# A change to a kernel

A Trainium2 kernel in raw Bass. Each change is traced through the code before it is run; then its result is given, and at the end why.

## The inputs

From the reference program:

~~~python
D_MODEL = 1024
BATCH = 1
SEQ = 256
DEPTH = 1
MEM_LEN = 256
HEAD_DIM = 64
LRU_WIDTH = D_MODEL // 2
LRU_BLOCKS = 8
LRU_BLOCK_W = LRU_WIDTH // LRU_BLOCKS
CONV_W = 4
LRU_C = 8.0
MOBA_HEADS = 4
MOBA_WIDTH = MOBA_HEADS * HEAD_DIM
MOBA_BLOCK = 256
MOBA_TOPK = 3
Q_CHUNK = 128
MEM_HEADS = 4
MEM_WIDTH = MEM_HEADS * HEAD_DIM
MIX_WIDTH = LRU_WIDTH + MOBA_WIDTH + MEM_WIDTH
IN_WIDTH = 2 * LRU_WIDTH + 3 * MOBA_WIDTH + MEM_WIDTH
D_FF = ((8 * D_MODEL // 3 + 127) // 128) * 128
NORM_EPS = 1e-6
DEPTH_2 = 2
CHUNK = 64
Q_BLOCK = 128
EPS = 1e-6
MAX_OFFSET = 4096
HG_HEADS = 4
HG_DK = 128
HG_DV = 128
HG_WIDTH = HG_HEADS * HG_DV
MLA_HEADS = 8
MLA_NOPE = 64
MLA_ROPE = 32
MLA_V = 64
MLA_Q_LORA = 384
MLA_KV_LORA = 256
MLA_DQK = MLA_NOPE + MLA_ROPE
MLA_WIDTH = MLA_HEADS * MLA_V
ROPE_BASE = 10000.0
N_EXPERTS = 16
N_GROUPS = 4
EXPERTS_PER_GROUP = N_EXPERTS // N_GROUPS
TOPK_GROUPS = 1
TOP_K = 2
D_EXPERT = 512
IN_COLS = int(sum(IN_SIZES))
_drawn_inputs = setup_inputs
def setup_inputs(seed=0):
    out = dict(first_inputs(seed))
    for name, value in second_inputs(seed + 1).items():
        if name != "x":
            out[name + "_2"] = value
    return out
def setup_inputs(seed=0):
    import zlib
    import numpy as np
    out = dict(_drawn_inputs(seed))
    spreads = {}
    factors = {'ffn1_norm': 3.167,
     'mix_norm': 4.784,
     'mem_norm': 8.0,
     'lru_a_b': 27.211,
     'lru_x_b': 21.348,
     'moba_q_norm': 6.528,
     'moba_k_norm': 4.124,
     'mem_q_norm': 5.165,
     'mem_k_norm': 8.0,
     'ffn2_norm': 3.191,
     'norm1_g_2': 4.068,
     'hg_lb_logits_2': 4.631,
     'hg_norm_g_2': 29.069,
     'q_norm_g_2': 21.704,
     'kv_norm_g_2': 19.268,
     'final_g_2': 8.724,
     'lru_conv_b': 3.359,
     'norm2_g_2': 8.0,
     'router_bias_2': 8.0}
    for name, (base, spread) in spreads.items():
        noise = np.random.default_rng([zlib.crc32(name.encode()), seed]).standard_normal(out[name].shape)
        drawn = base * np.exp(spread * noise) if base else spread * noise
        out[name] = __import__('jax').numpy.asarray(drawn.astype(out[name].dtype))
    for name, factor in factors.items():
        out[name] = (out[name] * factor).astype(out[name].dtype)
    return out
~~~

## The kernel

This version passes the check below. Parts that the changes do not touch are left out, as marked.

~~~python
from contextlib import ExitStack
import numpy as np
import concourse.bass as bass
from concourse import mybir
F32 = mybir.dt.float32
F32R = mybir.dt.float32r
I32 = mybir.dt.int32
U8 = mybir.dt.uint8
ALU = mybir.AluOpType
ACT = mybir.ActivationFunctionType
AX = mybir.AxisListType
P = 128
SEQ = 256
T = SEQ // P
D = 1024
KC = D // P
# ... lines 17 to 23 left out
HGH, DK = 4, 128
# ... lines 25 to 27 left out
NE, NG, EPG, DE = 16, 4, 4, 512
CHUNK = 64
FB = 256
RING = 6
TILE = 2048
LEVELS = [1, 2, 4, 8, 16, 32, 64, 128]
NEG = -1.0e30
MISC = QL + KVL + ROPE
MISC_AT = (0, FB, MISC - FB)
ADA = 6 * D
ADA_LOOP, ADA_EDGE = 1280, 512
ADA_OPS = 6 * KC
ARENA = 27200
PICKS = T * SEQ + P
# ... lines 42 to 52 stand in the diff
    if kind == "down":
        return 3 * n - 1 if c == n - 1 else 3 * c + 4
    off = {"gate": 0, "up": 1}[kind]
    return off if c == 0 else 3 * c - 1 + off
def build(nc, a):
    ctx = ExitStack()
    with ctx:
        def sb(name, shape, dt=F32):
            return ctx.enter_context(nc.sbuf_tensor("sb_" + name, shape, dt))
        def sem(name):
            return ctx.enter_context(nc.semaphore(name))
        bank = [ctx.enter_context(nc.psum_tensor(f"bank{i}", [P, 512], F32)) for i in range(8)]
        x = sb("x", [P, T, D])
        hT_at = nc.sbuf_base
# ... lines 67 to 93 left out
        ranks = sb("ranks", [P, 3, NE])
        rank = ranks[:, 0, :]
# ... lines 96 to 105 left out
        def view(at, *shape):
            n = int(np.prod(shape))
            assert at + n <= ARENA, (at, shape)
            v = arena[:, at:at + n]
            if len(shape) == 2:
                v = v.rearrange("p (a b) -> p a b", b=shape[1])
            if len(shape) == 3:
                v = v.rearrange("p (a b c) -> p a b c", b=shape[1], c=shape[2])
            if len(shape) == 4:
                v = v.rearrange("p (a b c d) -> p a b c d", b=shape[1], c=shape[2], d=shape[3])
            return v
# ... lines 117 to 189 left out
        tail_hi = rounded("tail_hi", 4096, 2, TILE)
        T_BANK, P_BANK = bank[6:8], (bank[0], bank[2])
        merged = view(16960, T, D)
        diag = view(19008, KC, P)
        oa = view(8192, T, 512)
        oa_sq = view(9216, 1024)
        h_full = tuple(z[:, :, :].rearrange("p a b -> p (a b)").rearrange("p (k s) -> p k s", k=4) for z in (small_a, small_b))
        scr = small_b[:, :, :].rearrange("p a b -> p (a b)")
        hgate = xn[:, 0, :].rearrange("p (h s) -> p h s", h=HGH)
        vh = xn[:, 1, :].rearrange("p (t c) -> p t c", t=T)
        cb = view(0, NE, SEQ)
        sel = view(4096, NE, P)
        ep = view(6144, HGH * SEQ)
        combT = view(7168, SEQ)[0:NE, :]
# ... lines 204 to 210 stand in the diff
        own_off = view(7441, 1)
        own_rank = view(7442, 1)
        above = view(7456, NE)
        turned_order = view(7472, NE)
        order_i = view(7488, 2, NE).bitcast(I32)
        comb = view(7520, T, NE)
        combT_sparse = view(7552, SEQ)[0:NE, :]
        moe_hi = rounded("moe_hi", 10240, 3, TILE)
        xw_parts = (rounded("xw_hi", 25120, KC, P), rounded("xw_lo", 26144, KC, P))
        xn_parts = (rounded("xn_hi", 14336, T, D), rounded("xn_lo", 16384, T, D))
        ye_parts = rounded("ye_parts", 16384, 2, D)
        ahead = (view(8192, TILE), view(10240, TILE), view(12288, TILE), xn[:, :, :].rearrange("p t d -> p (t d)"))
        put = rounded("put", 18432, SEQ)
        ye_half = view(16384, 512)
        ye_quarter = view(16384, SEQ)
        put_narrow = view(18432, SEQ)
# ... lines 227 to 229 left out
        rt = dist[:, :, :].rearrange("p t (a b) -> p (t a) b", b=T * NE)
        slot_no = view(24064, T * NE)
        before = view(24096, P)
        slot_row = view(24224, PICKS)
        pick_own = view(24224, T, P)
        off_f = view(24880, 2, NE)
        own = view(24912, T * NE)
        own2 = view(24944, 3, T)
        fin = level_mask[:, :, :].rearrange("p a b -> p (a b)")
        sel_r = over("sel_r", hT_at, NE, P)
        hid, hidT_hi, hidT_lo = small_a[:, 1, :], hid_hi[:, 0, :], hid_hi[:, 1, :]
        hidT_half, hidT_quarter = small_b[:, 0, 0:SEQ], small_b[:, 0, 0:P]
        def slots_of(e):
            return P if e in WIDE else QUART if e in QUARTER else HALF
# ... lines 244 to 250 stand in the diff
        rows, row_loads = {}, []
        def param(tile, name, ap, n):
            at = sum(v[2] for v in rows.values() if v[0] == tile)
            rows[name] = (tile, at, n)
            row_loads.append((tile, at, n, ap))
        def by_row(ap):
            return ap.rearrange("a (r c) -> (a r) c", c=P)
        param(0, "ffn1", by_row(a["ffn1_norm"]), 8)
        param(0, "mix", by_row(a["mix_norm"]), 8)
        param(0, "mem", by_row(a["mem_norm"]), 8)
        param(0, "ffn2", by_row(a["ffn2_norm"]), 8)
        param(0, "n1", by_row(a["norm1_g_2"]), 16)
        param(0, "n2", by_row(a["norm2_g_2"]), 16)
        param(0, "qn", by_row(a["q_norm_g_2"]), 6)
# ... lines 265 to 368 left out
        SLOT_COUNTS = dict(
            act=(("xg_act", KC // 2), ("moe_hi", 12 * len(WIDE)), ("pick_own", NE - 1),
                 ("wide_in", len(WIDE)), ("narrow_in", len(NARROW)), ("m_silu", NE), ("m_hid_hi", NE), ("ye_hi", NE), ("pos_out", NE // 2)),
            pe=(("gathered", KC), ("pos_turned", 2), ("pos_bc", NE // 2), ("w_psum", NE), ("m_hidT", NE), ("scattered", NE), ("put_round", len(QUARTER))),
            v=(("xg_dve", KC // 2), ("moe_lo", 6 * len(WIDE)), ("wide_lo", len(WIDE)), ("posT", 4), ("w_slot", NE),
               ("m_prod", NE), ("m_hid_lo", len(WIDE)), ("put", NE), ("ye_lo", len(WIDE))))
# ... lines 375 to 382 left out
        def wide_tile(kind, e):
            return 6 * WIDE.index(e) + FIRST.index(kind)
# ... lines 385 to 404 left out
        def _(sp):
# ... lines 406 to 423 left out
            for entry in stream:
# ... lines 425 to 428 left out
                if len(entry) == 4:
# ... lines 430 to 448 left out
                    def expert_at(p, i=0):
                        return sp.value_load(order_i[0:1, 0, bass.ds(TURN * i + p, 1)], min_val=0, max_val=NE - 1)
# ... lines 451 to 459 left out
                    def turn(first, before_, i=0):
                        for p in range(first, first + TURN):
# ... lines 462 to 465 left out
                    with sp.Fori(0, (NE - 4) // TURN - 1) as i:
                        turn(2 + TURN, expert_at(1 + TURN, i), i)
# ... lines 468 to 489 left out
                def step(i, c, first=False):
                    if pos or not first:
                        load(pos + ffn_pos(n, "gate", c), gate(i, c), i)
                    load(pos + ffn_pos(n, "up", c), up(i, c), i)
                    if not first:
# ... lines 495 to 501 left out
                with sp.Fori(0, turns) as i:
# ... lines 503 to 515 left out
        def _(pool):
            done = [0]
            def link(ins):
                done[0] += 1
                ins.then_inc(s["pool_chain"], 1)
                pool.wait_ge(s["pool_chain"], done[0])
# ... lines 522 to 525 left out
            pool.affine_select(out=ident[:, :], in_=ident[:, :], compare_op=ALU.not_equal, fill=1.0,
                               base=0, pattern=[[-1, P]], channel_multiplier=1).then_inc(s["ident"], 1)
            pool.dma_start(pos_i[:, :], a["positions_2"].rearrange("a (t p) -> p (a t)", p=P),
                           allow_slow_non_contiguous=True).then_inc(s["small_loads"], 16)
            for t in range(T):
                ins = pool.iota(dist[:, t, :], [[-1, SEQ]], base=t * P, channel_multiplier=1,
                                allow_small_or_imprecise_dtypes=True)
            link(ins)
            for t in range(T):
                ins = pool.affine_select(out=dist[:, t, :], in_=dist[:, t, :], compare_op=ALU.is_ge, fill=-NEG,
                                         base=t * P, pattern=[[-1, SEQ]], channel_multiplier=1)
# ... lines 537 to 542 left out
            for n in range(16):
                ins = pool.memset(rope_t[:, 0, 0, n:n + 1], float(inv[n]))
            link(pool.memset(router[:, :, NE:], 0.0))
            for h in range(2):
                pool.dma_start(router[:, 4 * h:4 * h + 4, 0:NE],
                               a["w_router_2"].rearrange("(h p k) e -> h p k e", h=2, p=P)[h]).then_inc(s["small_loads"], 16)
            pool.dma_start(rbias[:, :], a["router_bias_2"].partition_broadcast(P)).then_inc(s["small_loads"], 16)
            pool.wait_ge(s["zeroed"], 2)
            for g, name in ((0, "lru_a_w"), (1, "lru_x_w")):
                for half in range(2):
                    w = lru_w_all[half * HD:(half + 1) * HD, g, :, half * HD:(half + 1) * HD]
                    pool.dma_start(w, a[name][0].rearrange("(c h) i j -> h i c j", h=2)[half]).then_inc(s["small_loads"], 16)
            pool.wait_ge(s["silu"], 2)
            row = dict(channel_multiplier=0, allow_small_or_imprecise_dtypes=True)
            pool.iota(ranks[:, 0, :], [[-1, NE]], base=NE, **row)
            pool.iota(ranks[:, 1, :], [[1, NE]], base=0, **row)
            link(pool.memset(ranks[:, 2, 0:1], float(NE - 1)))
            for column, n in ((half_col, HALF), (quarter_col, QUART)):
# ... lines 561 to 572 stand in the diff
            upper = []
            for n, L in enumerate(LEVELS[:-1]):
                upper.append(level_mask[:, n, :].rearrange("p (m two c) -> p m two c", two=2, c=L)[:, :, 1, :])
                ins = pool.memset(upper[n], 1.0)
            link(ins)
            for n, L in enumerate(LEVELS[:-1]):
                ins = pool.affine_select(out=upper[n], in_=upper[n], compare_op=ALU.is_ge, fill=0.0,
                                         base=0, pattern=[[-2 * L, P // (2 * L)], [0, L]], channel_multiplier=1)
            link(ins)
            for n, L in enumerate(LEVELS[:-1]):
                pool.affine_select(out=upper[n], in_=upper[n], compare_op=ALU.is_ge, fill=0.0,
                                   base=L - 1, pattern=[[2 * L, P // (2 * L)], [0, L]], channel_multiplier=-1)
            link(pool.memset(level_mask[:, 7, :], 0.0))
            pool.affine_select(out=level_mask[:, 7, :], in_=level_mask[:, 7, :], compare_op=ALU.not_equal, fill=1.0,
                               base=0, pattern=[[-1, P]], channel_multiplier=1).then_inc(s["patterns"], 1)
            for l in range(LAYERS):
                pool.wait_ge(s["x"], 16 + 8 * l)
                pool.iota(slot_row, [[1, PICKS]], base=1, channel_multiplier=0, allow_small_or_imprecise_dtypes=True)
                pool.iota(slot_col[:, 0:1], [[0, 1]], base=0, channel_multiplier=1, allow_small_or_imprecise_dtypes=True)
# ... lines 592 to 595 left out
                pool.affine_select(out=before, in_=before, compare_op=ALU.is_ge, fill=0.0, base=-1,
# ... lines 597 to 603 left out
        def _(act):
# ... lines 605 to 648 left out
            def every_token(l):
# ... lines 650 to 662 left out
                with act.Fori(0, NE - 1) as i:
# ... lines 664 to 692 left out
            def ffn(name, n, base, between=None):
# ... lines 694 to 701 left out
                def silu(i, c):
                    p = c % 2
                    act.wait_ge(tiles_used, RING * i + (pos0 + ffn_pos(n, "gate", c) + 1))
                    if base + c >= 2:
                        act.wait_ge(s["hidden"], 2 * i + (base + c - 1))
                    A(small_a[:, p, :], bank[4 + 2 * p][:, :], ACT.Silu).then_inc(s["silu"], 1)
                def hidden(i, c):
                    act.wait_ge(s["product"], 2 * i + (base + c + 1))
                    A(hid_hi[:, c % 2, :], small_a[:, c % 2, :], ACT.Copy).then_inc(s["hid_hi"], 1)
                def step(i, c):
# ... lines 712 to 716 left out
                    silu(i, c)
                split(0, 1)
                silu(0, 0)
# ... lines 720 to 724 left out
                with act.Fori(0, turns) as i:
# ... lines 726 to 729 left out
            def sparse(l):
# ... lines 731 to 733 left out
                def hi(kind, e, i=0):
                    at, j = ring_at(pos0 + tile_of(kind, e)), wide_tile(kind, e)
                    act.wait_ge(ring_full[at % RING], 16 * TURN * i + 16 * (at // RING + 1))
# ... lines 737 to 747 left out
                def window(e, i=0):
                    off = act.value_load(order_i[0:1, 1, bass.ds(TURN * i + e, 1)], min_val=0, max_val=T * SEQ)
                    act.wait_ge(s["w_psum"], TURN * i + (NE * l + e))
                    if e in WIDE:
                        A(pick_own, pick[:, :, bass.ds(off, P)].bitcast(F32), ACT.Copy).then_inc(s["pick_own"], 1)
                        A(xw_parts[0][:, :, :], xg[:, :, bass.ds(off, P)], ACT.Copy)
                        A(xw_wide, xg[:, :, bass.ds(off, P)], ACT.Copy).then_inc(s["wide_in"], 1)
                    else:
                        n = slots_of(e)
                        A(pick_own.rearrange("p t (a s) -> p t a s", s=n),
                          pick[:, :, bass.ds(off, n)].bitcast(F32).unsqueeze(2).broadcast_to([P, T, P // n, n]),
                          ACT.Copy).then_inc(s["pick_own"], 1)
                        A(input_of(e), xg[:, :, bass.ds(off, n)], ACT.Copy).then_inc(s["narrow_in"], 1)
                def silu(e, i=0):
                    n = 4 * slots_of(e)
                    consumed("g1", e, i)
                    if e:
                        act.wait_ge(s["m_prod"], TURN * i + (NE * l + e))
                    A(small_a[:, 0, 0:n], bank[4][:, 0:n], ACT.Silu).then_inc(s["m_silu"], 1)
                def hid_high(e, i=0):
                    act.wait_ge(s["m_hidT"], TURN * i + (NE * l + e + 1))
                    if e in WIDE:
                        A(hidT_hi, bank[4][:, :], ACT.Copy).then_inc(s["m_hid_hi"], 1)
                    else:
                        A(hidT_quarter if e in QUARTER else hidT_half, bank[4][:, 0:4 * slots_of(e)], ACT.Copy).then_inc(s["m_hid_hi"], 1)
                def ye_high(e, i=0):
                    consumed("d1", e, i)
                    if e:
                        act.wait_ge(s["scattered"], TURN * i + (NE * l + e))
                    if e in WIDE:
                        for half in range(2):
                            ins = A(ye_parts[:, 0, half * 512:(half + 1) * 512], bank[6 + half][:, :], ACT.Copy)
                    elif e in QUARTER:
                        ins = A(ye_quarter, bank[6][:, 0:SEQ], ACT.Copy)
                    else:
                        ins = A(ye_half, bank[6][:, :], ACT.Copy)
                    ins.then_inc(s["ye_hi"], 1)
                def pos_copies(b):
                    for n in range(4):
                        act.wait_ge(s["pos_bc"], 8 * l + 4 * b + n + 1)
                        A(pos_bc[:, 8 * b + 2 * n:8 * b + 2 * n + 2, :], two[n], ACT.Copy).then_inc(s["pos_out"], 1)
                def wide(e, i=0):
                    hi("g0", e, i)
                    ye_high(e - 1, i)
                    hi("g1", e, i)
                    hi("u1", e, i)
                    window(e + 1, i)
                    silu(e, i)
                    hi("d0", e, i)
                    hid_high(e, i)
                def half_behind_wide(e, i=0):
                    hi("d1", e - 1, i)
                    ye_high(e - 1, i)
# ... lines 801 to 806 stand in the diff
                        window(e + 1, i)
                    silu(e, i)
                    if e + 1 in WIDE:
                        hi("u0", e + 1, i)
                    hid_high(e, i)
                for k in (0, 2, 4, 6):
                    expert_input(k)
                act.wait_ge(s["order"], l + 1)
                window(1)
                silu(0)
                hid_high(0)
                ye_high(0)
                pos_copies(0)
                pos_copies(1)
# ... lines 821 to 831 stand in the diff
                act.wait_ge(s[event], run)
                for r in rows_:
                    ins = A(dst[:, r, :], src(r), ACT.Exp, bias=stat[:, 4, r:r + 1], scale=scale,
                            accum_out=stat[:, 5, r:r + 1])
                return ins
            def gain(name, off=0):
                return lambda k: col(name, off + k)
            act.wait_ge(s["zeroed"], 1)
            for tile_, at, n, ap in row_loads[0::3]:
                act.dma_start(prow[at:at + n, tile_, :], ap).then_inc(s["rows_in_hw"], 16)
            for r, name in enumerate(HEAD_GAINS[0:2]):
                for half in range(2):
                    act.dma_start(prow[heads_row + r:heads_row + r + 1, 1, half * HD:(half + 1) * HD],
                                  a[name]).then_inc(s["rows_in_hw"], 16)
# ... lines 846 to 1094 left out
        def _(pe):
# ... lines 1096 to 1103 left out
            QUARTERS = ((0, 0), (0, 1), (1, 0), (1, 1))
# ... lines 1105 to 1156 left out
            def rows_parts(name, l_parts, out, start, stop, half_done=None, by_quarter=False):
                w = (ring_tile(mix_hi(name).unsqueeze(1), 0, 1024), ring_tile(w_lo, ring_at(place[name]), 1024))
                pe.wait_ge(s["mix_lo"], split_no[name] + 1)
                if by_quarter:
                    for t, half in QUARTERS:
# ... lines 1162 to 1166 left out
                        if (t, half) != QUARTERS[-1]:
                            ins.then_inc(s["acc_quarter"], 1)
# ... lines 1169 to 1191 left out
            def rows_product(pos, lhs, out, start, stop, i=0, by_quarter=False):
                landed(pos, i)
                w = slot_view(pos, 1024)
                for t, half in QUARTERS:
# ... lines 1196 to 1199 left out
                    if by_quarter and (t, half) != QUARTERS[-1]:
                        ins.then_inc(s["acc_quarter"], 1)
                ins.then_inc(tiles_used, 1)
            def every_token(l):
# ... lines 1204 to 1214 left out
                def down(e, i=0, first=False, last=False):
                    pe.wait_ge(s[f"full_dve.{l}"], 2 * i + (2 * e + 4))
                    h = small_b[:, :, :].rearrange("p a (b s) -> p (a b) s", b=2)
                    for kh, kind in enumerate(("d0", "d1")):
                        rows_product(pos0 + tile_of(kind, e), h[:, 2 * kh:2 * kh + 2, :], acc, first and kh == 0, last and kh == 1, i)
# ... lines 1220 to 1225 left out
                down(0, first=True)
                rows("u0", 1, bank[6:8], 0)
                gate_up(1)
                with pe.Fori(0, NE - 2) as i:
# ... lines 1230 to 1233 left out
                down(NE - 1, last=True)
            def ffn(name, n, base, turned):
# ... lines 1236 to 1238 left out
                def parts(i, q, kind):
                    pe.wait_ge(s["w_lo"], RING * i + (3 * base + q + 1))
                    return ring_tile(w_hi, q, kind), ring_tile(w_lo, pos0 + q, kind)
                def first(i, c, early=False):
                    p = c % 2
                    if base + c >= 2:
                        pe.wait_ge(s["hidden"], 2 * i + (base + c - 1))
# ... lines 1246 to 1258 left out
                def second(i, c, start=False, stop=False):
                    pe.wait_ge(s["hidden"], 2 * i + (base + c + 1))
                    w = parts(i, 3 * n - 1 if stop else 3 * c + 4, 1024)
                    for t, half in QUARTERS:
                        for kk in range(2):
                            for m, (hp, wp) in enumerate(PARTS):
                                h = hid_parts[hp][:, c % 2, kk * SEQ + t * P:kk * SEQ + (t + 1) * P]
                                ins = mm(acc[2 * t + half][:, :], h, w[wp][:, kk, half * 512:(half + 1) * 512],
                                         start=start and kk == 0 and m == 0, stop=stop and kk == 1 and m == 2)
                        if stop and (t, half) != QUARTERS[-1]:
                            ins.then_inc(s["acc_quarter"], 1)
                    ins.then_inc(tiles_used, 1)
                first(0, 0, early=True)
                j0, turns = loop_shape(n)
                for c in range(1, j0):
                    first(0, c)
                    second(0, c - 1, start=c == 1)
                with pe.Fori(0, turns) as i:
                    for c in (j0, j0 + 1):
                        first(i, c)
# ... lines 1279 to 1285 left out
            def sparse(l):
                pos0 = place[f"moe.{l}"]
                W6 = 6 * len(WIDE)
# ... lines 1289 to 1301 left out
                def whole(kind, e, n, i):
                    landed(pos0 + tile_of(kind, e), i, TURN)
                    return slot_view(pos0 + tile_of(kind, e), n)
                def rows(kind, e, out, kh, i=0):
                    if e not in WIDE:
# ... lines 1307 to 1319 left out
                    pe.wait_ge(s["wide_lo"], i + (len(WIDE) * l + WIDE.index(e) + 1))
# ... lines 1321 to 1326 left out
                def weights(e, i=0):
                    if e:
                        pe.wait_ge(s["pick_own"], TURN * i + ((NE - 1) * l + e))
                        if e - 1 in WIDE:
                            pe.wait_ge(s["m_hid_lo"], i + (len(WIDE) * l + WIDE.index(e - 1) + 1))
                        else:
                            pe.wait_ge(s["m_hid_hi"], TURN * i + (NE * l + e))
                    for t in range(T):
                        if e:
                            ins = mm(bank[4][:, 0:1], pick_own[:, t, :], comb[:, t, bass.ds(TURN * i + e, 1)], start=t == 0, stop=t == T - 1)
                        else:
                            for c in range(2):
                                ins = mm(bank[4][c * HALF:(c + 1) * HALF, 0:1], pick[:, t, 0:HALF].bitcast(F32),
                                         rt[:, 15, t * NE:t * NE + 1], start=t == 0, stop=t == T - 1)
                    ins.then_inc(s["w_psum"], 1)
                def down(e, i=0):
                    pe.wait_ge(s["m_hid_hi"], TURN * i + (NE * l + e + 1))
                    if e not in WIDE:
                        if e in QUARTER:
                            for kh, kind in enumerate(("d0", "d1")):
                                w = whole(kind, e, 1024, i)
                                for kk in range(2):
                                    for c in range(4):
                                        ins = mm(bank[6][c * QUART:(c + 1) * QUART, 0:SEQ],
                                                 hidT_quarter[:, (2 * kh + kk) * QUART:(2 * kh + kk + 1) * QUART],
# ... lines 1352 to 1362 left out
                        return
                    pe.wait_ge(s["m_hid_lo"], i + (len(WIDE) * l + WIDE.index(e) + 1))
                    h = [z.rearrange("p (k s) -> p k s", k=4) for z in (hidT_hi, hidT_lo)]
                    for kh, kind in enumerate(("d0", "d1")):
                        w = parts(kind, e, 1024, i)
                        for kk in range(2):
                            for m, (hp, wp) in enumerate(PARTS):
                                for half in range(2):
                                    ins = mm(bank[6 + half][:, :], h[hp][:, 2 * kh + kk, :], w[wp][:, kk, half * 512:(half + 1) * 512],
                                             start=kh == 0 and kk == 0 and m == 0, stop=kh == 1 and kk == 1 and m == 2)
                        ins.then_inc(tiles_used, 1)
                def scatter(e, i=0, first=False, last=False):
                    pe.wait_ge(s["put"], TURN * i + (NE * l + e + 1))
                    pe.wait_ge(s["ye_hi"], TURN * i + (NE * l + e + 1))
# ... lines 1377 to 1391 stand in the diff
                        return
                    for t in range(T):
                        if e in WIDE:
                            for hl in range(2):
                                for half in range(2):
                                    ins = mm(acc[2 * t + half][:, :], put[:, t * P:(t + 1) * P], ye_parts[:, hl, half * 512:(half + 1) * 512],
                                             start=first and hl == 0, stop=last and hl == 1)
                        else:
                            for c in range(2):
                                ins = mm(acc[2 * t + c][:, :], put_narrow[c * HALF:(c + 1) * HALF, t * P:(t + 1) * P],
                                         ye_half[c * HALF:(c + 1) * HALF, :], start=first, stop=last)
                    ins.then_inc(s["scattered"], 1)
                def turn_hidden(e, i=0):
                    pe.wait_ge(s["m_prod"], TURN * i + (NE * l + e + 1))
                    for j in range(slots_of(e) // QUART):
# ... lines 1407 to 1416 left out
                def gate_up(e, i=0):
                    pe.wait_ge(s["w_slot"], TURN * i + (NE * l + e + 1))
# ... lines 1419 to 1421 left out
                def expert(e, i=0):
                    rows("u0", e, bank[5], 0, i)
                    weights(e, i)
                    down(e - 1, i)
                    gate_up(e, i)
                    scatter(e - 1, i)
                    turn_hidden(e, i)
                gather()
                pe.wait_ge(s["xg_act"], (KC // 2) * l + 1)
                weights(0)
# ... lines 1432 to 1440 left out
                ins.then_inc(s["pos_turned"], 1)
                turn_hidden(0)
                pe.wait_ge(s["posT"], 4 * l + 3)
                for t in range(T):
                    ins = mm(bank[7][:, t * NE:(t + 1) * NE], combT_sparse[:, t * P:(t + 1) * P], turned_order[0:NE, :],
                             start=True, stop=True)
                ins.then_inc(s["pos_turned"], 1)
                down(0)
                spread(0)
                rows("u0", 1, bank[5], 0)
                spread(1)
                pe.wait_ge(s["posT"], 4 * (l + 1))
                weights(1)
                gate_up(1)
# ... lines 1455 to 1463 stand in the diff
                scatter(NE - 1, last=True)
                pe.wait_ge(s["scattered"], NE * (l + 1))
                pe.sem_inc(s["acc_quarter"], 1)
            def ada_sums(l, out):
                pe.wait_ge(s["ada_sum"], ADA_OPS * (l + 1))
                for n, (row, half) in enumerate((4 * q + r, half) for q in range(3) for half in range(2) for r in range(4)):
                    g = 32 * (row % 4)
                    m = 2 * row + half
                    ins = mm(out[g:g + 32, half * FB:(half + 1) * FB], row_pick[:, 12 - row:44 - row], ada_cols(m),
                             start=n < 4, stop=n >= 16, skip_group_check=True)
                ins.then_inc(s["ada_turned"], 1)
            def ada_turn(l, out):
                pe.wait_ge(s["ada_rows"], l + 1)
                pe.wait_ge(s["small_in"], 1)
# ... lines 1478 to 1500 left out
            pe.wait_ge(s["product"], n1)
# ... lines 1502 to 1597 left out
            for l in range(LAYERS):
# ... lines 1599 to 1743 left out
                for n in range(2):
                    rows_parts(f"br_a{n}.{l}", [z[:, 2 * n:2 * n + 2, :] for z in oaT_parts], acc, n == 0, n == 1,
# ... lines 1746 to 1753 left out
                for n in range(4):
                    pe.wait_ge(s["mT_dve"], 4 * l + n + 1)
                    rows_parts(f"w_out{n}.{l}", [z[:, 2 * n:2 * n + 2, :] for z in mT_parts], acc, n == 0, n == 3,
# ... lines 1757 to 1792 left out
                with pe.If(fits_ < 1):
# ... lines 1794 to 1805 left out
                    pe.sem_inc(s["acc_quarter"], 4)
# ... lines 1807 to 1812 left out
        def _(v):
            done = [0]
            def link(ins):
                done[0] += 1
                ins.then_inc(s["dve_chain"], 1)
                v.wait_ge(s["dve_chain"], done[0])
# ... lines 1819 to 1823 left out
            def inverse_root(n, width, meanwhile=None, first=0):
                sums, mean, root, inv, fix = [stat[:, q, first:first + n] for q in (0, 1, 2, 3, 6)]
# ... lines 1826 to 1880 left out
            def every_token(l):
# ... lines 1882 to 1893 left out
                with v.Fori(0, NE - 1) as i:
# ... lines 1895 to 1922 left out
            def ffn_begin(name, base):
                slot = place[name] % RING
                for half in range(2):
                    v.wait_ge(s["w_hi"], 6 * base + half + 1)
# ... lines 1927 to 1929 left out
            def ffn(name, n, base, between=(), behind=KC):
                pos0 = place[name]
                def split(i, q):
                    for half in range(2):
                        v.wait_ge(s["w_hi"], 2 * RING * i + (2 * (3 * base + q) + half + 1))
# ... lines 1935 to 1938 left out
                def product(i, c):
                    p = c % 2
                    v.wait_ge(s["silu"], 2 * i + (base + c + 1))
                    v.wait_ge(tiles_used, RING * i + (pos0 + ffn_pos(n, "up", c) + 1))
                    tt(small_a[:, p, :], small_a[:, p, :], bank[5 + 2 * p][:, :], M).then_inc(s["product"], 1)
                def hidden(i, c):
                    p = c % 2
                    v.wait_ge(s["hid_hi"], 2 * i + (base + c + 1))
# ... lines 1947 to 1965 left out
                def step(i, c, meanwhile=lambda n: None):
# ... lines 1967 to 1969 left out
                    product(i, c - 1)
# ... lines 1971 to 1984 left out
                with v.Fori(0, turns) as i:
# ... lines 1986 to 1989 left out
                product(0, n - 1)
# ... lines 1991 to 1994 left out
            def sparse(l):
                pos0 = place[f"moe.{l}"]
                def lo(kind, e, i=0):
                    slot, j = ring_at(pos0 + tile_of(kind, e)) % RING, wide_tile(kind, e)
                    for half in range(2):
                        v.wait_ge(s["moe_hi"], 12 * i + (12 * len(WIDE) * l + 2 * j + half + 1))
# ... lines 2001 to 2007 left out
                def wide_input(e, i=0):
                    v.wait_ge(s["wide_in"], i + (len(WIDE) * l + WIDE.index(e) + 1))
                    tt(xw_parts[1][:, :, :], xw_wide, xw_parts[0][:, :, :].bitcast(F32), ALU.subtract).then_inc(s["wide_lo"], 1)
                def weights(e, i=0):
                    v.wait_ge(s["w_psum"], TURN * i + (NE * l + e + 1))
                    cp(w_slot, bank[4][:, 0:1]).then_inc(s["w_slot"], 1)
                def product(e, i=0):
                    n = 4 * slots_of(e)
                    v.wait_ge(s["w_slot"], TURN * i + (NE * l + e + 1))
                    v.wait_ge(s["m_silu"], TURN * i + (NE * l + e + 1))
                    v.wait_ge(tiles_used, STEP * i + (pos0 + tile_of("u1", e) + 1))
                    stt(hid[:, 0:n], small_a[:, 0, 0:n], w_slot, bank[5][:, 0:n], M, M).then_inc(s["m_prod"], 1)
                def hid_low(e, i=0):
                    v.wait_ge(s["m_hid_hi"], TURN * i + (NE * l + e + 1))
                    tt(hidT_lo, bank[4][:, :], hidT_hi.bitcast(F32), ALU.subtract).then_inc(s["m_hid_lo"], 1)
                def puts(e, i=0):
                    if e:
                        v.wait_ge(s["scattered"], TURN * i + (NE * l + e))
                    else:
                        v.wait_ge(s["pos_out"], 8 * l + 8)
                    out, slots = (put[:, :], slot_col) if e in WIDE else (put_narrow, quarter_col if e in QUARTER else half_col)
                    ts(out, pos_bc[:, bass.ds(TURN * i + e, 1), :], slots, None, ALU.is_equal).then_inc(s["put"], 1)
                def ye_low(e, i=0):
                    v.wait_ge(s["ye_hi"], TURN * i + (NE * l + e + 1))
                    for half in range(2):
                        c = slice(half * 512, (half + 1) * 512)
                        ins = tt(ye_parts[:, 1, c], bank[6 + half][:, :], ye_parts[:, 0, c].bitcast(F32), ALU.subtract)
                    ins.then_inc(s["ye_lo"], 1)
                def wide(e, i=0):
                    weights(e, i)
                    puts(e - 1, i)
                    lo("g0", e, i)
                    lo("g1", e, i)
                    lo("u1", e, i)
                    product(e, i)
                    lo("d0", e, i)
                    hid_low(e, i)
                def half_behind_wide(e, i=0):
                    weights(e, i)
                    lo("d1", e - 1, i)
# ... lines 2048 to 2053 stand in the diff
                    if e + 1 in WIDE:
                        wide_input(e + 1, i)
                    product(e, i)
                    if e + 1 in WIDE:
                        lo("u0", e + 1, i)
                for k in (1, 3, 5, 7):
                    expert_input(k)
                weights(0)
                order_row(bank[6])
                v.wait_ge(s["routed"], 3 * l + 3)
                cp(sel_r[0:NE, :, :], turned_order[0:NE, :].unsqueeze(2).broadcast_to([NE, NE, P])).then_inc(s["posT"], 1)
                product(0)
                v.wait_ge(s["pos_turned"], 3 * l + 2)
                cp(posT[0:NE, :], bank[0][0:NE, 0:SEQ]).then_inc(s["posT"], 1)
                cp(combT_sparse, bank[0][0:NE, SEQ:2 * SEQ]).then_inc(s["posT"], 1)
                v.wait_ge(s["pos_turned"], 3 * l + 3)
                cp(comb.rearrange("p t e -> p (t e)"), bank[7][:, 0:T * NE]).then_inc(s["posT"], 1)
# ... lines 2071 to 2081 stand in the diff
            def quarter_done():
                quarters[0] += 1
                v.wait_ge(s["acc_quarter"], quarters[0])
            def add_to_x(scale, whole_done, out=acc, behind_first=lambda half: None):
                for t, half in ((0, 0), (0, 1), (1, 0), (1, 1)):
                    if t and half:
                        mean_square(0)
                        whole_done()
                    else:
                        quarter_done()
                    xs = x[:, t, half * 512:(half + 1) * 512]
                    stt(xs, out[2 * t + half][:, :], scale, xs, M, AD).then_inc(s["x"], 1)
                    if t == 0:
                        behind_first(half)
            def add_gated_to_x(whole_done):
                for t, half in ((0, 0), (0, 1), (1, 0), (1, 1)):
# ... lines 2098 to 2103 left out
                    link(tt(xn[:, t, c], acc[2 * t + half][:, :], gbc[:, c], M))
# ... lines 2105 to 2124 left out
            def rope_angles():
# ... lines 2126 to 2135 left out
                for n, quarter in ((0, 0.25), (1, 0.0)):
                    link(ts(rope_t[:, 2], rope_t[:, 1], 1 / two_pi, quarter, M, AD))
# ... lines 2138 to 2142 left out
                    link(ts(rope_t[:, 7], rope_t[:, 6], quarter * two_pi, 3.1415925, AD, ALU.min))
# ... lines 2144 to 2230 left out
            inverse_root(16, HD, lambda: taps(2), first=16)
# ... lines 2232 to 2312 left out
            for l in range(LAYERS):
# ... lines 2314 to 2391 left out
                def span(n, L):
# ... lines 2393 to 2401 left out
                    else:
# ... lines 2403 to 2405 left out
                        wide = lambda z: z.broadcast_to([P, HGH, CHUNK])
                        both = stat[:, 7, 16:16 + HGH].unsqueeze(2)
                        cp(dst[:, :, 2, :], src[:, :, 2, :])
                        tt(dst[:, :, 3, :], src[:, :, 3, :], wide(end(2)), AD)
                        tt(dst[:, :, 1, :], src[:, :, 1, :], wide(end(1)), ALU.subtract)
                        link(tt(both, end(0), end(1), AD))
                        ins = tt(dst[:, :, 0, :], src[:, :, 0, :], wide(both), ALU.subtract)
# ... lines 2413 to 2514 left out
                for t in range(T):
# ... lines 2516 to 2519 left out
                    for half_ in range(2):
                        c = slice(half_ * 512, half_ * 512 + 512)
                        ins = stt(merged[:, t, c], G[:, t, 0, c], 1.0, acc[2 * t + half_][:, :], AD, M)
# ... lines 2523 to 2591 left out
                tt(rt[:, 5, 8:9], most[:, len(WIDE):len(WIDE) + 1], rt[:, 5, 12:13], ALU.max)
                ts(rt[:, 5, 16:16 + NE - 2], count[:, 2:NE], float(QUART), None, ALU.is_gt)
                link(tt(off_f[:, 1, :], off_f[:, 0, :], count, ALU.subtract))
                v.tensor_reduce(rt[:, 5, 10:11], rt[:, 5, 16:16 + NE - 2], AX.X, AD)
                ts(rt[:, 5, 9:10], most[:, 0:1], float(P), None, ALU.is_le)
                link(stt(rows3(own), rows3(bank[1][:, 0:2 * NE]), 1.0, off_f[:, 1:2, :].broadcast_to([P, T, NE]), AD, AD))
                link(stt(rt[:, 5, 11:12], rt[:, 5, 10:11], float(len(WIDE) + N_HALF - 1), rt[:, 5, 9:10], ALU.is_le, M))
                stt(fits[:, 0:1], rt[:, 5, 8:9], float(HALF), rt[:, 5, 11:12], ALU.is_le, M).then_inc(s["fits"], 1)
                stt(key[:, 2:NE], count[:, 2:NE], float(NE), rank[:, 2:NE], M, AD)
# ... lines 2601 to 2616 left out
                ts(turned_order, ranks[:, 2, :], own_rank, None, ALU.is_equal).then_inc(s["routed"], 1)
# ... lines 2618 to 2664 left out
~~~

## The check

Each version is built for the chip and then run in the instruction-level simulator with its race detector on. The run must end, and the outputs must be finite and agree with the reference within bounds. A version can fail by a data race, a semaphore race, a deadlock, NaN or inf, wrong values, a read of memory that it has not written, or a refusal by the build. The simulator fills memory that was never written with NaN and refuses most reads of bytes that still belong to an earlier tile.

## Change 1, to the kernel above

~~~diff
--- before.py
+++ after.py
@@ -42,11 +42,12 @@
 ORDER = ("u0", "d0", "d1", "g0", "g1", "u1")
 FIRST = ("u0", "g0", "g1", "u1", "d0", "d1")
 HALF, QUART = P // 2, P // 4
-WIDE = (3, 6, 9, 12)
+WIDE = (5, 8, 11)
 NARROW = tuple(p for p in range(1, NE) if p not in WIDE)
-QUARTER = (2, 5, 8, 11, 14, 15)
+QUARTER = (2, 4, 7, 10, 13, 15)
 N_HALF = len(NARROW) - len(QUARTER)
 TURN = 3
+TURN_0, TURNS = 4, 3
 STEP = 6 * TURN
 AHEAD = 4
 def ffn_pos(n, kind, c):
@@ -204,7 +205,6 @@
         xg = view(0, KC, PICKS)
         xw_quarter = view(5120, KC, QUART)
         xw_half = view(5632, KC, HALF)
-        xw_last = view(5632, KC, QUART)
         xw_wide = view(6144, KC, P)
         key = view(7424, NE)
         own_key = view(7440, 1)
@@ -244,7 +244,7 @@
         def input_of(e):
             if e == 0:
                 return xg[:, :, 0:HALF]
-            return xw_half if e not in QUARTER else xw_last if e == NE - 1 else xw_quarter
+            return xw_quarter if e in QUARTER else xw_half
         acc = bank[0:4]
         IN_BANK = [bank[n] for n in (4, 5, 0, 1, 2, 3, 6, 7)]
         two = [b[:, :].rearrange("p (a c) -> p a c", a=2) for b in bank]
@@ -561,12 +561,11 @@
                 for g in range(P // n):
                     link(pool.iota(column[g * n:(g + 1) * n, :], [[0, 1]], base=0, channel_multiplier=1,
                                    allow_small_or_imprecise_dtypes=True))
-            n_wide = len(WIDE)
-            pool.memset(ranks[:, 2, 1:2], float(NE - 2))
-            for p, first in ((2, n_wide + N_HALF - 1), (3, 0), (4, n_wide)):
-                ins = pool.iota(ranks[:, 2, p::TURN], [[1, len(range(p, NE, TURN))]], base=first, **row)
-            link(ins)
-            pool.memset(ranks[:, 2, NE - 1:NE], float(NE - 3))
+            n_wide, n_half = len(WIDE), N_HALF - 1
+            for p, first in ((TURN_0, n_wide + n_half), (TURN_0 + 1, 0), (TURN_0 + 2, n_wide + 1)):
+                pool.iota(ranks[:, 2, p:p + TURN * TURNS:TURN], [[1, TURNS]], base=first, **row)
+            for p, of_count in ((1, NE - 2), (2, NE - 5), (3, n_wide), (13, NE - 4), (14, n_wide + n_half - 1), (15, NE - 3)):
+                pool.memset(ranks[:, 2, p:p + 1], float(of_count))
             pool.memset(level_mask[:, 0:7, :], 0.0)
             link(pool.memset(chunk_seg[:, :], 1.0))
             pool.memset(chunk_seg[:, :].rearrange("p (m c) -> p m c", c=CHUNK)[:, :, 0:1], 0.0)
@@ -801,6 +800,11 @@
                     window(e + 1, i)
                     silu(e, i)
                     hid_high(e, i)
+                def half(e):
+                    ye_high(e - 1)
+                    window(e + 1)
+                    silu(e)
+                    hid_high(e)
                 def quarter(e, i=0):
                     ye_high(e - 1, i)
                     if e < NE - 1:
@@ -821,11 +825,14 @@
                 window(2)
                 silu(1)
                 hid_high(1)
-                with act.Fori(0, (NE - 4) // TURN) as i:
-                    quarter(2, i)
-                    wide(3, i)
-                    half_behind_wide(4, i)
-                quarter(14)
+                quarter(2)
+                half(3)
+                with act.Fori(0, TURNS) as i:
+                    quarter(TURN_0, i)
+                    wide(TURN_0 + 1, i)
+                    half_behind_wide(TURN_0 + 2, i)
+                quarter(13)
+                half(14)
                 quarter(15)
                 ye_high(15)
             def softmax_exp(event, run, src, dst, rows_, scale):
@@ -1377,15 +1384,15 @@
                     if e in WIDE:
                         pe.wait_ge(s["ye_lo"], i + (len(WIDE) * l + WIDE.index(e) + 1))
                     if e in QUARTER:
-                        for n in range(2):
-                            for t in range(T):
-                                for half in range(2):
-                                    c = 2 * half + n
-                                    ins = mm(acc[2 * t + half][:, n * SEQ:(n + 1) * SEQ], put_narrow[c * QUART:(c + 1) * QUART, t * P:(t + 1) * P],
-                                             ye_quarter[c * QUART:(c + 1) * QUART, :], start=first, stop=last and n == 1)
-                                    if last and n == 1 and (t, half) != QUARTERS[-1]:
-                                        ins.then_inc(s["acc_quarter"], 1)
-                            if n == 0:
+                        for turn_ in range(2):
+                            for t, half in QUARTERS:
+                                n = turn_ ^ t
+                                c = 2 * half + n
+                                ins = mm(acc[2 * t + half][:, n * SEQ:(n + 1) * SEQ], put_narrow[c * QUART:(c + 1) * QUART, t * P:(t + 1) * P],
+                                         ye_quarter[c * QUART:(c + 1) * QUART, :], start=first, stop=last and turn_ == 1)
+                                if last and turn_ == 1 and (t, half) != QUARTERS[-1]:
+                                    ins.then_inc(s["acc_quarter"], 1)
+                            if turn_ == 0:
                                 ins.then_inc(s["put_round"], 1)
                                 pe.wait_ge(s["put_round"], i + (len(QUARTER) * l + QUARTER.index(e) + 1))
                         ins.then_inc(s["scattered"], 1)
@@ -1455,9 +1462,12 @@
                 pe.wait_ge(s["pos_out"], 8 * l + 8)
                 scatter(0, first=True)
                 turn_hidden(1)
-                with pe.Fori(0, (NE - 4) // TURN) as i:
-                    for e in (2, 3, 4):
+                expert(2)
+                expert(3)
+                with pe.Fori(0, TURNS) as i:
+                    for e in range(TURN_0, TURN_0 + TURN):
                         expert(e, i)
+                expert(13)
                 expert(14)
                 expert(15)
                 down(NE - 1)
@@ -2048,6 +2058,10 @@
                     puts(e - 1, i)
                     ye_low(e - 1, i)
                     product(e, i)
+                def half(e):
+                    weights(e)
+                    puts(e - 1)
+                    product(e)
                 def quarter(e, i=0):
                     weights(e, i)
                     puts(e - 1, i)
@@ -2071,11 +2085,14 @@
                 weights(1)
                 puts(0)
                 product(1)
-                with v.Fori(0, (NE - 4) // TURN) as i:
-                    quarter(2, i)
-                    wide(3, i)
-                    half_behind_wide(4, i)
-                quarter(14)
+                quarter(2)
+                half(3)
+                with v.Fori(0, TURNS) as i:
+                    quarter(TURN_0, i)
+                    wide(TURN_0 + 1, i)
+                    half_behind_wide(TURN_0 + 2, i)
+                quarter(13)
+                half(14)
                 quarter(15)
                 puts(NE - 1)
             quarters = [0]
~~~

### Trace

1. Hunks in order.
   - Constants: `WIDE` becomes (5, 8, 11), `QUARTER` becomes (2, 4, 7, 10, 13, 15), and `TURN_0, TURNS = 4, 3` is new.
   - `xw_last` goes, and `input_of` picks `xw_quarter` or `xw_half`.
   - Pool: `ranks[:, 2, :]` is filled by three strided iotas and six memsets, and one `link` goes.
   - ACT: new `half(e)`. The loop covers 4, 5, 6 for three turns, with 2, 3 ahead and 13, 14, 15 behind.
   - PE: quarter scatter reordered by `n = turn_ ^ t` over banks 0..3, `put_round`, `acc_quarter`.
   - PE and Vector sequences reshaped like ACT's.

2. Kinds. `NARROW` = (1,2,3,4,6,7,9,10,12,13,14,15), 12 entries. `N_HALF` = 12 - 6 = 6: positions 1, 3, 6, 9, 12, 14. The loop turns are (4,5,6), (7,8,9), (10,11,12), each quarter, wide, half. The tail 13, 14, 15 is quarter, half, quarter. Every traced body matches its kind.

3. Rank table: is it still a permutation? `n_wide` = 3, `n_half` = 5.
   - Slice 4:13:3 gives positions 4, 7, 10 = 8, 9, 10. Slice 5:14:3 gives 5, 8, 11 = 0, 1, 2. Slice 6:15:3 gives 6, 9, 12 = 4, 5, 6.
   - Memsets: 1→14, 2→11, 3→3, 13→12, 14→7, 15→13. Position 0 has 15 from before.
   - All of 0..15 appear once. Wide ranks are 0-2, half ranks 3-7, quarter ranks 8-13; positions 0 and 1 keep 15 and 14 and stay half-sized.

4. Is the removed `link(ins)` missed? Formerly the iota from 3 reached column 15, and a memset then overwrote it, so the two were ordered. The new writes touch disjoint columns. The next `link(pool.memset(chunk_seg...))` stands behind them, as it did behind the old last memset. No overlapping pair remains.

5. Does the capacity test follow? `most[:, len(WIDE):len(WIDE) + 1]` is now the fourth largest, required to be at most 64. The number above 32 must be at most `len(WIDE) + N_HALF - 1` = 8, so ranks 8..13 fit 32 slots. Rank 0 must be at most 128. Data that fails takes `every_token`, which the diff leaves alone. The computation of `key` for experts 0 and 1 is left out, and no printed change feeds it.

6. Input buffers. `xw_quarter` is 5120..5375, `xw_half` 5632..6143, `xw_wide` 6144..7167. The sequence from 1 is half, quarter, half, quarter, wide, half, quarter, wide and so on to half 12, quarter 13, half 14, quarter 15. Adjacent positions never share, so `xw_last` has no purpose left. Reuse at distance two is new for 1→3 and 2→4. `window(3)` waits `w_psum` >= 3, raised by `weights(2)`, which PE issues after `gate_up(1)`. The Trainium skill's TensorE page says matmuls start and complete in program order, so input 1 has been read. The same holds for 2→4, 12→14 and 13→15.

7. Semaphores with a loop index.
   - `put_round`: `i + QUARTER.index(e) + 1`. `scatter(2)` waits 1; `scatter(4, i)` waits 2, 3, 4; `scatter(13)` 5; `scatter(15)` 6. One increment each: equal.
   - `wide_in`, `wide_lo`, `m_hid_lo`, `ye_lo`: index of 5 is 0, so waits are 1, 2, 3.
   - `moe_hi`: 12 per turn, 36 per layer, as in `SLOT_COUNTS`.
   - `pick_own`: windows 1..15 are each called once, fifteen in all, equal to `NE - 1`. `window(4)` comes from `half(3)` and `window(15)` from `half(14)`.
   - `narrow_in`: 12 increments. Its PE wait is left out; indices of 4, 7, 10 are 3, 5, 7 and of 6, 9, 12 are 4, 6, 8, the old stride of two.

8. SP is unchanged. Its loop has (16-4)//3 - 1 = 3 trips from position 5 on. Does it match PE's order? PE still uses u0 of e, d0 and d1 of e-1, then g0, g1, u1, for every e from 2 on in ascending order. `TURN` still advances ring counts by 48 and `tiles_used` by 18. The body of `tile_of` is left out.

9. Can the new `half(3)` deadlock? ACT `ye_high(2)` needs PE `down(2)` and scattered >= 2. `scatter(1)` is in `expert(2)` and needs `puts(1)` and `ye_high(1)`, both in `quarter(2)`. `down(2)` needs `hid_high(2)`, issued earlier. `weights(3)` needs `window(3)` from `quarter(2)`. Vector's `half(3)` waits w_psum 4, then scattered 2, then m_silu 4. Nothing circles. Trip i=0 begins with `ye_high(3)`, `window(5)`, `puts(3)`, whose counts continue. After the loop, `quarter(13)` handles `ye_high(12)` and `puts(12)`, both half, and `half(14)` handles quarter 13.

10. Bank hazards around the half steps. `down(e)` overwrites bank 6 after `m_hid_hi` e+1, and ACT's `ye_high(e-1)` precedes `hid_high(e)`. Bank 4 is rewritten by `weights(e)` after `m_hid_hi` e. `e - 1 in WIDE` holds only for 6, 9, 12 and takes `m_hid_lo`. Position 4 follows half 3, 6 or 9, so its non-wide branch is right on all trips.

11. Quarter scatter. Turn 0: bank 0 with c=0, bank 1 c=2, bank 2 c=1, bank 3 c=3. Turn 1: bank 0 c=1, bank 1 c=3, bank 2 c=0, bank 3 c=2. All eight (t, half, n) products occur once, with columns n*256 and c = 2*half+n matching. The PSUM page warns that two row tiles writing one bank collide. Within a turn each bank has one writer, and the `put_round` wait separates turns. The next scatter waits for `put`, which waits for `scattered`.

12. Stop and quarter signals. In the last call, turn 1 finishes banks 0, 1, 2 in order and each raises `acc_quarter`; bank 3 is covered by the scattered wait and `sem_inc`. In banks 2 and 3 the stop now lands on columns 0..255 rather than 256..511. Does that lose anything? The skill says `last_mm` has no effect on hardware, and starts come only from `scatter(0)`. A half-bank stop was already the form used, so bank-level closure is unchanged.

13. Name clashes: `half` is now a function in the ACT and Vector `sparse`. Printed uses `for half in range(2)` lie inside nested functions and are local to them; no top-level loop in either sequence rebinds it. `quarter(2)` skips `hi("u0", 3)` because 3 is not wide, and `quarter(4)` does `hi` and `lo` for 5. The slot-release wait inside `hi` is left out; six tiles per turn is a multiple of its three slots.

14. Weighing. No fault was found. The riskiest new access is `window(3)` writing `xw_half` two positions after expert 1, closed by `act.wait_ge(s["w_psum"], TURN * i + (NE * l + e))`. Next is the reordered scatter, closed by the `put_round` wait. The residual risk is the left-out `tile_of`, `narrow_in` and `hi` release lines. The forecast is a pass.

Verdict before the run: it passes the check (chance of passing: 85 in 100).

### Result

The version passed the check.

## Why change 1 passed

A near version failed with a data race:

~~~text
RaceCondition: Single-core race (core 0)
READ(sb_arena) without proper synchronization with prior op WRITE(sb_arena) which is Activation instruction #623, but this READ is only synchronized with Activation instructions through #620.
Prior Instruction I-2471 : ACT Activation out=[dt.float32@sb_arena_set+5632:[[27200, 128], [1, 256]]] in=[dt.float32@sb_arena_set:R[Activation_tmp_2469][[27200, 128], [640, 8], [1, 32]], 0, 1, 0] func=ActivationFunctionType.Copy  update:S[narrow_in]++1
[cut]
~~~

From that version to this one:

~~~diff
--- before.py
+++ after.py
@@ -206,5 +206,4 @@
         xw_quarter = view(5120, KC, QUART)
         xw_half = view(5632, KC, HALF)
-        xw_last = view(5632, KC, QUART)
         xw_wide = view(6144, KC, P)
         key = view(7424, NE)
@@ -246,5 +245,5 @@
             if e == 0:
                 return xg[:, :, 0:HALF]
-            return xw_half if e not in QUARTER else xw_last if e == NE - 1 else xw_quarter
+            return xw_quarter if e in QUARTER else xw_half
         acc = bank[0:4]
         IN_BANK = [bank[n] for n in (4, 5, 0, 1, 2, 3, 6, 7)]
~~~

The easiest place to break is the input staging of position 15. In PE's `expert(14)`, `weights(14)` comes before `gate_up(14)`. ACT's `half(14)` calls `window(15)`, whose `act.wait_ge(s["w_psum"], TURN * i + (NE * l + e))` is met by `weights(14)`, so it can write input 15 while PE still has to read input 14. Position 14 is now half-sized and lives in `xw_half`, 5632 to 6143. `return xw_quarter if e in QUARTER else xw_half` puts input 15 at 5120 to 5375, apart from it.

The near version kept `xw_last` at 5632. Its message shows that write: 256 elements at `+5632`, a `[8, 32]` read shape, `narrow_in` incremented. The read, cut from the message, is likely `gate_up(14)` fetching `xw_half`. Before the change 14 was in `QUARTER` and used `xw_quarter`, which is what made `xw_last` safe.

The rule comes from the code: the `w_psum` wait frees only the buffer of the position two back, because `weights(e)` follows `gate_up(e-1)`. Neighbouring positions must not share words. In the new order sizes differ between neighbours from 1 to 15, so two narrow buffers beside the wide ones (`xw_wide` and `xw_parts`) suffice.

The trace in hindsight. The forecast was right. Step 6 decided it: neighbouring positions never share a buffer, and a buffer used again two positions later is freed through `weights(e)` issued after `gate_up(e-1)`. Its remark that `xw_last` has no purpose left is true but short of the point: kept, it would overlay position 14's `xw_half`.

Steps 5, 7, 8 and 13 leaned partly on left-out lines: the `key` of experts 0 and 1, PE's `narrow_in` wait, `tile_of`, and the release wait in `hi`. The pass settles those doubts for the simulated run; a chip run is not run.

To carry over. When a change reorders or resizes the items of a pipeline that stages the next input early, list the buffer range of each neighbouring pair, tail items with special buffers included, and check which earlier reader the release wait really covers.
